# A change to a kernel

A Trainium2 kernel in raw Bass. Each change is traced through the code before it is run; then its result is given, and at the end why.

## The inputs

From the reference program:

~~~python
D_MODEL = 1024
BATCH = 1
SEQ = 1024
DEPTH = 1
CHUNK = 64
LEFT_CHUNKS = 8
BAND = (LEFT_CHUNKS + 1) * CHUNK
D_MIX = D_MODEL
D_ATTN = D_MIX // 2
D_CONV = D_MIX - D_ATTN
HEAD_DIM = 64
N_HEADS = D_ATTN // HEAD_DIM
CONV_GROUPS = 8
CONV_WIDTH = 3
MAX_REL = 128
N_REL = 2 * MAX_REL + 1
D_FF = 2816
N_SUB = 3
FFN_RES = 0.5
EPS = 1e-6
NEG_INF = -1e30
kernel_name = "hybrid_chunked_attn_shortconv_macaron_adaln"
_drawn_inputs = setup_inputs
def setup_inputs(seed: int = 0) -> dict:
    key = jax.random.key(seed)
    ks = jax.random.split(key, 24)
    f32 = jnp.float32
    D, L = D_MODEL, DEPTH
    nrm = lambda k, shape, s: jax.random.normal(k, shape, f32) * s
    return {
        "x": nrm(ks[0], (BATCH, SEQ, D), 1.0),
        "c": nrm(ks[1], (BATCH, D), 1.0),
        "w_ada": nrm(ks[2], (L, D, N_SUB * 3 * D), 0.1 * D ** -0.5),
        "b_ada": nrm(ks[3], (L, N_SUB * 3 * D), 0.01),
        "g_norm": 1.0 + nrm(ks[4], (L, N_SUB, D), 0.02),
        "w_ffn1_in": nrm(ks[5], (L, D, 2 * D_FF), D ** -0.5),
        "w_ffn1_out": nrm(ks[6], (L, D_FF, D), D_FF ** -0.5),
        "w_in": nrm(ks[7], (L, D, 3 * D_ATTN + 3 * D_CONV), D ** -0.5),
        "q_norm_g": 1.0 + nrm(ks[8], (L, HEAD_DIM), 0.02),
        "k_norm_g": 1.0 + nrm(ks[9], (L, HEAD_DIM), 0.02),
        "rel_bias": nrm(ks[10], (L, N_HEADS, N_REL), 0.2),
        "w_conv": nrm(ks[11], (L, CONV_WIDTH, D_CONV), CONV_WIDTH ** -0.5),
        "b_conv": nrm(ks[12], (L, D_CONV), 0.01),
        "g_attn_out": 1.0 + nrm(ks[13], (L, D_ATTN), 0.02),
        "g_conv_out": 1.0 + nrm(ks[14], (L, D_CONV), 0.02),
        "w_out": nrm(ks[15], (L, D_MIX, D), D_MIX ** -0.5),
        "w_ffn2_in": nrm(ks[16], (L, D, 2 * D_FF), D ** -0.5),
        "w_ffn2_out": nrm(ks[17], (L, D_FF, D), D_FF ** -0.5),
        "g_final": 1.0 + nrm(ks[18], (L, D), 0.02),
    }
def setup_inputs(seed=0):
    import zlib
    import numpy as np
    out = dict(_drawn_inputs(seed))
    spreads = {}
    factors = {'q_norm_g': 7.396,
     'k_norm_g': 6.485,
     'b_conv': 8.0,
     'g_attn_out': 105.656,
     'g_conv_out': 117.761,
     'g_final': 24.434,
     'rel_bias': 3.398,
     'w_ffn2_in': 4.925,
     'w_ffn2_out': 4.928}
    for name, (base, spread) in spreads.items():
        noise = np.random.default_rng([zlib.crc32(name.encode()), seed]).standard_normal(out[name].shape)
        drawn = base * np.exp(spread * noise) if base else spread * noise
        out[name] = __import__('jax').numpy.asarray(drawn.astype(out[name].dtype))
    for name, factor in factors.items():
        out[name] = (out[name] * factor).astype(out[name].dtype)
    return out
~~~

## The kernel

This version passes the check below. Parts that the changes do not touch are left out, as marked.

~~~python
from contextlib import ExitStack
import concourse.bass as bass
from concourse import mybir
F32 = mybir.dt.float32
F32R = mybir.dt.float32r
ALU = mybir.AluOpType
ACT = mybir.ActivationFunctionType
P = 128
D = 1024
S = 1024
FF = 2816
HALVES = 2
T = S // HALVES
TT = T // P
KD = D // P
KH = KD // 2
KF = FF // P
DA = D // 2
KA = DA // P
# ... lines 20 to 34 left out
STEPS = 7
OC = (NG + 1) // 2
OQ = STEPS * OC
HW = NG * T
FI = (0, 180)
FO = (74, 254)
MX = (116, 148)
MIX_CHUNKS = 24
# ... lines 43 to 48 left out
GATE0, UP0, GATE1, UP1 = (1, 2), (2, 3), (3, 1), (0, 0)
# ... lines 50 to 54 left out
ADA_TILES = 3 * 3 * KD
ADA_START = 17
NORM_TILES = [KD, KD, KD, KD, KA, KD, KA, KD, KD, KD]
STAT_BANK = (0, 1, 4, 6, 1, 6, 6, 0, 4, 6)
NORM_CONV = (4, 6)
NORM_IN_MIX = (3, 5)
NORM_OF_MIX = (5, 7)
NORM_OF_OUT = ((2, 3), (8, 9))
SM_BADA, SM_GN, SM_GF, SM_QG, SM_KG, SM_WC, SM_BC, SM_GC = 0, 72, 96, 104, 105, 106, 118, 122
SM_COLS = 126
def norm_sq(n):
    return sum(NORM_TILES[2:n])
def norm_acc(n):
    return sum(1 + t for t in NORM_TILES[2:n])
def build(nc, xT, w_ada, c_row, small, w_f1i, w_f1o, w_mix, w_mo, w_f2i, w_f2o, bias_ext, g_attn, out):
# ... lines 70 to 76 left out
    KB = 1024
    x = at("x", HALVES * KD * T, F32, 0)
    R_H = 32 * KB
    h_hi = at("h_hi", KD * T, F32R, R_H)
    h_lo = at("h_lo", KD * T, F32R, R_H + 16 * KB)
# ... lines 82 to 86 left out
    R_T = 192 * KB
    sq = at("sq", T, F32, R_T)
    tmp = at("tmp", T, F32, R_T + 2 * KB)
    acc = at("acc", T, F32, R_T + 4 * KB)
    rstd = at("rstd", HALVES * T, F32, R_T + 6 * KB)
    qsq = at("qsq", T, F32, R_T + 10 * KB)
    qrow = at("qrow", T, F32, R_T + 12 * KB)
    R_S = R_T + 14 * KB
    ident = at("ident", P, F32, R_S)
    sm = at("sm", SM_COLS, F32, R_S + 512)
# ... lines 97 to 105 left out
    rinv = tiny("rinv", 8)
    mhalf = tiny("mhalf", 8)
    one2 = tiny("one2", 3)
# ... lines 109 to 134 left out
    a21 = at("a21", HW, F32, 86 * KB)
    a22 = at("a22", HW, F32, 108 * KB)
# ... lines 137 to 140 left out
    out_sb1 = at("out_sb1", KD * T, F32, R_H + 16 * KB)
# ... lines 142 to 153 left out
    bias = at("bias", 2 * KD * T, F32, R_H)
# ... lines 155 to 160 left out
    def col(t, start, n):
        return t[:, bass.ds(start, n)]
    ctx = ExitStack()
    with ctx:
        pair = [ctx.enter_context(nc.psum_tensor(f"pair{i}", [P, 1024], F32)) for i in range(4)]
        bank = [pair[i // 2][:, (i % 2) * 512:(i % 2 + 1) * 512] for i in range(8)]
# ... lines 167 to 170 left out
        def sem(name):
            return ctx.enter_context(nc.semaphore(name))
# ... lines 173 to 177 left out
        ada_done = sem("ada_done")
# ... lines 179 to 196 left out
        first_mm = sem("first_mm")
# ... lines 198 to 205 left out
        hs_out = sem("hs_out")
        hs_last = sem("hs_last")
        a11_in = [sem(f"a11_in{c}") for c in range(OC)]
        a21_in = [sem(f"a21_in{c}") for c in range(OC)]
        a22_in = [sem(f"a22_in{c}") for c in range(OC)]
# ... lines 211 to 228 left out
        h_hi_done = sem("h_hi_done")
        h_ready = sem("h_ready")
        st_sq = sem("st_sq")
        st_acc = sem("st_acc")
        sq_done = sem("sq_done")
        acc_done = sem("acc_done")
        stat_mm = sem("stat_mm")
        var_done = sem("var_done")
        pow_done = sem("pow_done")
        bc_done = sem("bc_done")
        rstd_done = sem("rstd_done")
# ... lines 240 to 255 left out
        y_tmp = sem("y_tmp")
# ... lines 257 to 276 left out
        oc_mm = sem("oc_mm")
        oa_mm = sem("oa_mm")
# ... lines 279 to 284 stand in the diff
        UNITS = TT * HEADS
        AHEAD = (4, 2)
        H_EARLY, H_LATE = 5, 7
        CONV_STATS, CONV_SPREAD = (5, 6), (7, 8)
# ... lines 289 to 318 left out
        def mod_col(sub, part, k):
            return (3 * sub + part) * KD + k
        def shift(sub, k):
            f = mod_col(sub, 0, k)
            return mod[:, f:f + 1]
        def a_scale(sub, k):
            f = mod_col(sub, 1, k)
            return mod[:, f:f + 1]
# ... lines 327 to 332 stand in the diff
            return (c + 3 - 3 * F) % RING
        def out_slot(F, q):
            return (q + 2 + F) % RING
        def mix_slot(n):
            return (n - MX[0]) % RING
# ... lines 338 to 349 left out
        def xt(half, k):
            return col(x, (half * KD + k) * T, T)
# ... lines 352 to 358 left out
        def stored(F, g):
            return (48 * NG - 16) * F + 48 * (g + 1)
# ... lines 361 to 369 left out
        def _(sp):
# ... lines 371 to 396 left out
            def hid_last(F):
                sp.wait_ge(hid1_done, NG * (F + 1))
                a = (NG - 1) * T
                sp.dma_start(hs[4:6, :, a:a + T].rearrange("b p c -> p b c"),
                             gbuf[(NG - 1) % 2][1][:].rearrange("p (b c) -> p b c", b=2)).then_inc(hs_last, 16)
            def down_load(F, q, dst, c, done):
                w = w_f1o if F == 0 else w_f2o
                a, n = 2 * T * c, out_w(c)
                sp.dma_start(col(dst, a, n), w[q, :, a:a + n]).then_inc(done[c], 16)
            def hid_load(F, m):
                s, c = m // OC, m % OC
                if m >= 2:
                    sp.wait_ge(hid_ready, OQ * F + m - 1)
                a, n = 2 * T * c, out_w(c)
                sp.dma_start(col(raw, m % RAW * CW, n), hs[STEP_HS[s], :, a:a + n]).then_inc(hraw_in[m % RAW], 16)
# ... lines 412 to 415 left out
            def ffn_loads(F):
# ... lines 417 to 463 left out
                for c in range(4, OC):
                    down_load(F, 0, a11, c, a11_in)
                sp.wait_ge(w_ready, n + 7)
                hid_load(F, 1)
                last_ada(5)
                hid_store(F, g - 1)
                sp.wait_ge(w_used, n + 4)
                for c in range(OC):
                    down_load(F, 1, a21, c, a21_in)
                hid_load(F, 2)
                sp.wait_ge(w_used, n + 5)
                for c in range(OC - 1):
                    down_load(F, 3, a22, c, a22_in)
                hid_load(F, 3)
                sp.wait_ge(hs_out, stored(F, g - 1))
                hid_load(F, 4)
                hid_last(F)
                sp.wait_ge(hs_last, 16 * (F + 1))
                hid_load(F, 5)
                sp.wait_ge(w_used, n + 7)
                down_load(F, 3, a22, OC - 1, a22_in)
                for m in range(6, OQ):
                    if m == 8:
                        hid_store(F, g)
                        sp.wait_ge(hs_out, (48 * NG - 16) * (F + 1))
                        if F == 0:
                            sp.wait_ge(ada_done, ADA_TILES)
# ... lines 491 to 575 left out
        def _(pool):
# ... lines 577 to 642 left out
            for mx in range(2):
                b, inn = MX[mx], MIX_CHUNKS
                nrm = NORM_IN_MIX[mx]
# ... lines 646 to 661 left out
                def out_lo(m):
                    n = b + inn + m
                    pool.wait_ge(w_hi_done, n + 1)
                    sl, rs = mix_slot(n) * CW, raw_slot(n) * CW
                    nc.gpsimd.tensor_tensor(col(w_lo, sl, CW), col(raw, rs, CW), col(w_hi, sl, CW).bitcast(F32),
                                            ALU.subtract).then_inc(w_ready, 1)
# ... lines 668 to 713 left out
                for m in range(KD):
                    n = NORM_OF_MIX[mx]
                    pool.wait_ge(sq_done, norm_sq(n) + 1 + m)
                    pool.wait_ge(acc_done, norm_acc(n) + 1 + m)
                    nc.gpsimd.tensor_tensor(acc[:], acc[:], sq[:], ALU.add).then_inc(acc_done, 1)
            power(7)
# ... lines 720 to 725 stand in the diff
                G, n = NG * F + g, in_chunk(F, g, c)
                kind = (KINDS if g else FIRST_KINDS[F])[c]
# ... lines 728 to 754 left out
            def out_hi(F, q):
                s, c = q // OC, q % OC
                n = FO[F] + q
                a, w = 2 * T * c, out_w(c)
                kind = STEP_KINDS[s]
                if kind == "A11":
                    act.wait_ge(a11_in[c], 16 * (F + 1))
                    src = a11
                elif kind == "S1":
                    act.wait_ge(os1_sum, OC * F + c + 1)
                    src = a22
                elif kind == "S2":
                    act.wait_ge(os2_sum, OC * F + c + 1)
                    src = a22
                elif kind == "S4":
                    act.wait_ge(os4_sum, OC * F + c + 1)
                    src = a12
                elif kind == "S3":
                    act.wait_ge(os3_sum, OC * F + c + 1)
                    src = a11
                elif kind == "A22":
                    act.wait_ge(a22_in[c], 32 * (F + 1))
                    src = a22
                else:
                    act.wait_ge(a12_in[c], 32 * (F + 1))
                    src = a12
                act.wait_ge(w_used, n - 3)
                nc.scalar.copy(col(w_hi, out_slot(F, q) * CW, w), col(src, a, w)).then_inc(w_hi_done, 1)
            def hid_hi(F, m):
                s, c = m // OC, m % OC
                w = out_w(c)
                dst, _, o = hid_pos(s, c)
                act.wait_ge(hraw_in[m % RAW], 16 * (OQ * F // RAW + m // RAW + 1))
                if s == 5:
                    act.wait_ge(w_ready, FO[F] + 4 * OC + c + 1)
                elif s == 6:
                    act.wait_ge(w_used, FO[F] + 5 * OC + c + 1)
                elif m < 2:
                    act.wait_ge(w_used, in_chunk(F, NG - 1, 0) + 1)
                elif m < RING:
                    act.wait_ge(w_used, in_chunk(F, NG - 1, 5) + 1)
                else:
                    act.wait_ge(w_used, FO[F] + m - 3)
                nc.scalar.copy(col(dst, o, w), col(raw, m % RAW * CW, w)).then_inc(hid_hi_done, 1)
            def mix_hi(n):
                L = n - MX[0]
                act.wait_ge(raw_in[raw_slot(n)], 16 * (L // RAW + 1))
                act.wait_ge(w_used, n - 3)
                nc.scalar.copy(col(w_hi, mix_slot(n) * CW, CW), col(raw, raw_slot(n) * CW, CW)).then_inc(w_hi_done, 1)
            def square(src, n, t):
                s = norm_sq(n) + t
                a = norm_acc(n) + (1 + t if t else 0)
                if s:
                    act.wait_ge(acc_done, a)
                nc.scalar.activation(sq[:], src, ACT.Square).then_inc(sq_done, 1)
            def spread(n, dst):
                act.wait_ge(bc_done, n + 1)
                nc.scalar.copy(dst, bank[STAT_BANK[n]][:]).then_inc(rstd_done, 1)
            def h_part(inst, m, sub):
                act.wait_ge(h_tmp, KD * inst + m + 1)
                nc.scalar.activation(col(h_hi, m * T, T), tmp[:], ACT.Identity, bias=shift(sub, m)).then_inc(h_hi_done, 1)
            def store(m):
# ... lines 817 to 822 stand in the diff
            def square_first(hf, t):
                s = KD * hf + t
# ... lines 825 to 829 left out
                nc.scalar.activation(col(start_ring, s % START * T, T), xt(hf, t), ACT.Square).then_inc(st_sq, 1)
            def block_hi(F, k):
                act.wait_ge(u1_done, KD * F + k + 1)
                dst = cb_hi(B12, k) if k < KH else cb_hi(B22, k - KH)
                nc.scalar.activation(dst, xt(1, k), ACT.Identity, bias=shift(2 * F, k)).then_inc(cb_hi_done, 1)
            def t1_hi(F, k):
                act.wait_ge(t1_done, KH * F + k + 1)
                nc.scalar.copy(cb_hi(0, k), xt(0, k)).then_inc(cb_hi_done, 1)
            def t2_hi(F, k):
                act.wait_ge(t2_done, KH * F + k + 1)
                nc.scalar.copy(cb_hi(1, k), xt(0, k)).then_inc(cb_hi_done, 1)
# ... lines 841 to 844 left out
            def t4_hi(F, k):
                act.wait_ge(t4_done, KH * F + k + 1)
                act.wait_ge(hs_out, stored(F, 0))
                nc.scalar.copy(cb_hi(4, k), xt(1, KH + k)).then_inc(cb_hi_done, 1)
            def first_silu0(F):
                act.wait_ge(first_mm, 2 * F + 1)
                if F == 0:
                    act.wait_ge(ada_done, ADA_START)
                nc.scalar.activation(gz[0][:], pair[GATE0[F]][:], ACT.Silu).then_inc(silu0_done, 1)
# ... lines 854 to 856 left out
            def copy_s1(F, g):
# ... lines 858 to 861 left out
                if g > 2:
                    act.wait_ge(hs_out, stored(F, g - 2))
                nc.scalar.copy(gbuf[g % 2][0][:], pair[g % 2][:]).then_inc(s1_copy, 1)
            def copy_s5(F, g):
                act.wait_ge(w_used, in_chunk(F, g, 1) + 1)
# ... lines 867 to 873 stand in the diff
                nc.scalar.copy(gbuf[g % 2][1][:], pair[g % 2][:]).then_inc(s2_copy, 1)
# ... lines 875 to 880 left out
            def groups(F):
                for g in range(1, NG):
# ... lines 883 to 910 left out
                    if last:
                        out_hi(F, 2)
                        hid_hi(F, 2)
            def down(F):
# ... lines 915 to 923 stand in the diff
                    if s == 5 and c == 0:
                        for e in range(KH):
                            act.wait_ge(xu_done, 28 * F + 16 + e + 1)
                            square(xt(0, KH + e), n0, KH + e)
                    if s == 5 and c == 3:
                        spread(n0, col(rstd, 0, T))
# ... lines 930 to 935 stand in the diff
                            h_part(1, k, 1)
# ... lines 937 to 947 stand in the diff
            act.wait_ge(small_in, 16)
# ... lines 949 to 952 left out
            spread(0, col(rstd, 0, T))
# ... lines 954 to 980 left out
            for mx in range(2):
                b = MX[mx]
                nrm = NORM_IN_MIX[mx]
# ... lines 984 to 998 left out
                def k_out(i):
# ... lines 1000 to 1002 left out
                    nc.scalar.activation(dst, bank[TT + i].rearrange("p (t c) -> p t c", t=KA), ACT.Identity,
                                         scale=sm[:, SM_KG:SM_KG + 1]).then_inc(qk_done, 1)
# ... lines 1005 to 1059 left out
                def y_square(qt):
# ... lines 1061 to 1063 left out
                    nc.scalar.activation(sq[:], ytok[:], ACT.Square, accum_out=ssum[:]).then_inc(ysq_done, 1)
                def y_split(qt):
# ... lines 1066 to 1071 left out
                    nc.scalar.copy(dst, src).then_inc(ya_hi_done, 1)
                for s in range(AHEAD[mx]):
                    softmax(s)
                for s in range(UNITS):
                    if s + AHEAD[mx] < UNITS:
                        softmax(s + AHEAD[mx])
                    if s < KA:
# ... lines 1079 to 1085 stand in the diff
                    if s % HEADS == 2 and s > HEADS:
                        y_square(s // HEADS - 1)
# ... lines 1088 to 1093 left out
                if mx == 1:
                    for m in range(KH):
                        mix_hi(b + MIX_CHUNKS + KH + m)
                        act.wait_ge(h_tmp, KD * 3 + m + 1)
                        nc.scalar.activation(col(h_hi, m * T, T), xt(0, m), ACT.Identity, bias=shift(2, m))\
                            .then_inc(h_hi_done, 1)
                for m in range(KD):
                    if mx == 0:
                        h_part(2, m, 1)
                    elif m < KH:
                        k = KH + m
                        act.wait_ge(h_tmp, KD * 3 + k + 1)
                        nc.scalar.activation(col(h_hi, k * T, T), xt(0, k), ACT.Identity, bias=shift(2, k))\
                            .then_inc(h_hi_done, 1)
# ... lines 1108 to 1111 left out
                    act.dma_start(xs[mx, :, m * T:(m + 1) * T], xt(mx, m)).then_inc(xs_out, 16)
# ... lines 1113 to 1122 left out
            for k in range(KH):
                t2_hi(1, k)
            first_silu1(1)
# ... lines 1126 to 1133 stand in the diff
            nc.vector.memset(yvar[:], 0.0).then_inc(x_done, CREDIT)
            nc.vector.memset(rrec[:], 0.0).then_inc(hid0_done, CREDIT)
# ... lines 1136 to 1143 left out
            def out_lo(F, q):
                s, c = q // OC, q % OC
                kind = STEP_KINDS[s]
                src = {"A11": a11, "S3": a11, "S1": a22, "S2": a22, "A22": a22}.get(kind, a12)
                a, w, o = 2 * T * c, out_w(c), out_slot(F, q) * CW
                dve.wait_ge(w_hi_done, FO[F] + q + 1)
                nc.vector.tensor_tensor(col(w_lo, o, w), col(src, a, w), col(w_hi, o, w).bitcast(F32),
                                        ALU.subtract).then_inc(w_ready, 1)
            def hid_lo(F, m):
                s, c = m // OC, m % OC
                w = out_w(c)
                hi, lo, o = hid_pos(s, c)
                dve.wait_ge(hid_hi_done, OQ * F + m + 1)
                nc.vector.tensor_tensor(col(lo, o, w), col(raw, m % RAW * CW, w), col(hi, o, w).bitcast(F32),
                                        ALU.subtract).then_inc(hid_ready, 1)
            def mix_lo(n):
                o = mix_slot(n) * CW
                dve.wait_ge(w_hi_done, n + 1)
                nc.vector.tensor_tensor(col(w_lo, o, CW), col(raw, raw_slot(n) * CW, CW),
                                        col(w_hi, o, CW).bitcast(F32), ALU.subtract).then_inc(w_ready, 1)
            def add_square(n, t):
                dve.wait_ge(sq_done, norm_sq(n) + t + 1)
                dve.wait_ge(acc_done, norm_acc(n) + t + 1)
                nc.vector.tensor_tensor(acc[:], acc[:], sq[:], ALU.add).then_inc(acc_done, 1)
            def mean(n):
                width = NORM_TILES[n] * P
                dve.wait_ge(stat_mm, n + 1)
                if n:
                    dve.wait_ge(pow_done, n)
                nc.vector.tensor_scalar(var[:, 0:TT], bank[STAT_BANK[n]][:, 0:TT], 1.0 / width, EPS,
                                        ALU.mult, ALU.add).then_inc(var_done, 1)
                if 1 <= n < 9:
                    nc.vector.memset(acc[:], 0.0).then_inc(acc_done, 1)
            def h_first(inst, m, sub, hf):
                dve.wait_ge(h_ready, KD * inst + m)
                nc.vector.scalar_tensor_tensor(tmp[:], xt(hf, m), a_scale(sub, m), col(rstd, hf * T, T),
                                               ALU.mult, ALU.mult).then_inc(h_tmp, 1)
            def h_second(inst, m, sub):
                dve.wait_ge(h_hi_done, KD * inst + m + 1)
                nc.vector.scalar_tensor_tensor(col(h_lo, m * T, T), tmp[:], shift(sub, m),
                                               col(h_hi, m * T, T).bitcast(F32), ALU.add, ALU.subtract)\
                    .then_inc(h_ready, 1)
            chain = [0]
            def link(ins):
                chain[0] += 1
                ins.then_inc(mod_chain, 1)
                dve.wait_ge(mod_chain, chain[0])
            def modulation(sub, parts, k0=0, k1=KD):
                for part in parts:
                    f, e = mod_col(sub, part, k0), mod_col(sub, part, k1)
                    d, b_ = mod[:, f:e], sm[:, SM_BADA + f:SM_BADA + e]
                    link(nc.vector.tensor_tensor(d, d, b_, ALU.add))
                    if part == 1:
                        lo, hi = sub * KD + k0, sub * KD + k1
                        link(nc.vector.scalar_tensor_tensor(d, d, 1.0, sm[:, SM_GN + lo:SM_GN + hi],
                                                            ALU.add, ALU.mult))
                    if part == 2:
                        w = 1.0 if sub == 1 else 0.5
                        link(nc.vector.tensor_scalar(d, d, 1.0, w, ALU.add, ALU.mult))
# ... lines 1203 to 1282 left out
            def shift_step(F):
                f = mod_col(2 * F, 0, 0)
                link(nc.vector.tensor_tensor(dsh[:, KH * F:KH * (F + 1)], mod[:, f + KH:f + KD], mod[:, f:f + KH],
                                             ALU.subtract))
# ... lines 1287 to 1354 left out
            def down_sums(F, q):
# ... lines 1356 to 1367 left out
                if 0 <= c < OC:
# ... lines 1369 to 1371 left out
                    nc.vector.tensor_tensor(col(a12, a, w), col(a12, a, w), col(a22, a, w), ALU.subtract).then_inc(os4_sum, 1)
                c = q - 16
                if 0 <= c < OC:
                    a, w = 2 * T * c, out_w(c)
                    dve.wait_ge(os2_sum, OC * F + c + 1)
                    nc.vector.tensor_tensor(col(a11, a, w), col(a11, a, w), col(a21, a, w), ALU.subtract).then_inc(os3_sum, 1)
            def x_update(F, s, e):
                half, k = STEP_X[s]
                if e == 0 and s in (0, 1, 2, 5):
                    dve.wait_ge(xl_in[(0, 1, 2, 5).index(s)], 16 * (F + 1))
                if e < KH - 1:
                    dve.wait_ge(fo_done, 3 * STEPS * F + 3 * s + e + 1)
                else:
                    dve.wait_ge(w_used, FO[F] + OC * (s + 1))
                d = xt(half, k + e)
                nc.vector.scalar_tensor_tensor(d, bank[STEP_BANKS[s][e]][:], gate(2 * F, k + e), d,
                                               ALU.mult, ALU.add).then_inc(xu_done, 1)
# ... lines 1389 to 1402 stand in the diff
                        for e in range(KH):
                            add_square(n0, KH + e)
                    if s == 5 and c == 2:
                        mean(n0)
                    if s == 6 and c < KH:
                        add_square(n1, c)
# ... lines 1409 to 1429 stand in the diff
            dve.wait_ge(small_in, 16)
            nc.vector.tensor_scalar(qg[:], sm[:, SM_QG:SM_QG + 1], HD ** -0.5, None, ALU.mult)
            dve.wait_ge(sc_done, 1)
            for t in range(1, KD):
# ... lines 1434 to 1440 left out
            dve.wait_ge(ada_done, KD)
            modulation(0, (0, 1), 0, KH)
            dve.wait_ge(rstd_done, 1)
# ... lines 1444 to 1484 left out
            sums_t2(0)
# ... lines 1486 to 1497 stand in the diff
                nrm = NORM_IN_MIX[mx]
                dve.wait_ge(h_ready, KD * (mx + 2))
                for c in range(4):
                    mix_lo(b + RING + c)
                mean(nrm)
                def qk_mean(i):
# ... lines 1504 to 1509 left out
                    nc.vector.tensor_scalar(qvar[:, o:o + HEADS], qsum[:, o:o + HEADS], 1.0 / HD, EPS,
                                            ALU.mult, ALU.add).then_inc(qvar_done, 1)
# ... lines 1512 to 1536 left out
                for c in range(8):
                    ct = c % 4
# ... lines 1539 to 1548 left out
                    if c >= 4:
# ... lines 1550 to 1553 left out
                        dve.wait_ge(cg_done, KA * mx + ct + 1)
                        dve.wait_ge(w_used, b + MIX_CONV + c + 1)
                        nc.vector.tensor_tensor(ug[:, 2:UW], bank[ct][:], cgt, ALU.mult).then_inc(cv_chain, 1)
                        dve.wait_ge(halo_done, 2 * KA + ct + 1 if mx else 2 * ct + 1)
                        if mx == 0:
                            dve.wait_ge(cv_chain, cv + 1)
                            nc.vector.tensor_copy(halo[:, 2 * ct:2 * ct + 2], ug[:, T:UW]).then_inc(halo_done, 1)
                        dve.wait_ge(cv_chain, cv + 1)
                        nc.vector.tensor_scalar(cgt, ug[:, 2:UW], wc(2, ct), sm[:, SM_BC + ct:SM_BC + ct + 1],
                                                ALU.mult, ALU.add).then_inc(cv_chain, 1)
                        for tap in (1, 0):
                            dve.wait_ge(cv_chain, cv + 3 - tap)
                            nc.vector.scalar_tensor_tensor(cgt, ug[:, tap:tap + T], wc(tap, ct), cgt,
                                                           ALU.mult, ALU.add).then_inc(cv_chain, 1)
                def conv_gate(ct):
                    dve.wait_ge(w_used, b + MIX_CONV + 8 + ct + 1)
                    dve.wait_ge(cv_chain, 4 * (KA * mx + ct) + 4)
                    nc.vector.tensor_tensor(col(yc, ct * T, T), bank[GATE_B[ct]][:], col(cg, ct * T, T), ALU.mult)\
# ... lines 1572 to 1581 stand in the diff
                    g = UNITS * mx + s
                    dve.wait_ge(s_mm, g + 1)
# ... lines 1584 to 1589 left out
                    nc.vector.tensor_tensor_reduce(
                        out=s_buf(mx, s, nb * P), in0=spair(s)[:, 0:nb * P],
                        in1=col(bias, bias_at(mx, h) + bias_cols(mx) - nb * P, nb * P),
                        scale=-1.0, scalar=3e38, op0=ALU.add, op1=ALU.min,
# ... lines 1594 to 1692 left out
                for m in range(KD):
                    if mx == 0:
                        h_first(2, m, 1, 1)
                        h_second(2, m, 1)
# ... lines 1697 to 1699 left out
                    x_out(m)
                    if m % 2:
# ... lines 1702 to 1708 stand in the diff
            in_lo(1, 1, 0)
            sums_t1(1)
# ... lines 1711 to 1713 left out
            sums_t4(1)
            first_hid1(1)
# ... lines 1716 to 1724 stand in the diff
                nc.tensor.matmul(dst, lh, rh, start=first, stop=False)
                nc.tensor.matmul(dst, lh, rl, start=False, stop=False)
                return nc.tensor.matmul(dst, ll, rh, start=False, stop=last)
            def more(dst, lh, ll, rh, rl, first):
                nc.tensor.matmul(dst, lh, rh, start=first, stop=False, skip_group_check=True)
                nc.tensor.matmul(dst, lh, rl, start=False, stop=False, skip_group_check=True)
# ... lines 1731 to 1736 left out
            def start_stats(n):
                pe.wait_ge(st_acc, (KD - 1) * (n + 1))
                for t in range(TT):
                    mm = nc.tensor.matmul(bank[STAT_BANK[n]][:, t:t + 1], acc[:, t * P:(t + 1) * P], one2[:, 0:1],
                                          start=True, stop=True)
                mm.then_inc(stat_mm, 1)
            def norm_stats(n):
                pe.wait_ge(acc_done, norm_acc(n) + 1 + NORM_TILES[n])
                for t in range(TT):
# ... lines 1746 to 1751 stand in the diff
                    r = rinv[:, t:t + 1]
                    src = bass.AP(r.tensor, r.offset, [list(r.ap[0]), [0, P]])
                    mm = nc.tensor.transpose(bank[STAT_BANK[n]][:, t * P:(t + 1) * P], src, ident[:])
                mm.then_inc(bc_done, 1)
# ... lines 1756 to 1761 left out
            def in_mm(kind, par, slot, j, k):
                if kind == "A11":
                    rh, rl = act_tile(h_hi, h_lo, k)
                elif kind == "A12":
                    rh, rl = act_tile(h_hi, h_lo, KH + k)
                else:
# ... lines 1768 to 1774 stand in the diff
                for k in range(KH):
                    if block == "B11":
                        pe.wait_ge(h_ready, 3 * KD * F + k + 1)
                        rh, rl = act_tile(h_hi, h_lo, k)
                    elif block == "B21":
                        pe.wait_ge(h_ready, 3 * KD * F + KH + k + 1)
                        rh, rl = act_tile(h_hi, h_lo, KH + k)
                    elif block == "B12":
                        pe.wait_ge(cb_ready, CBN * F + k + 1)
                        rh, rl = cb_hi(B12, k), cb_lo(B12, k)
                    else:
                        pe.wait_ge(cb_ready, CBN * F + KH + k + 1)
# ... lines 1787 to 1792 stand in the diff
                plain(0, 1, "B11", UP0, True)
                start_stats(1)
                norm_spread(1)
                plain(0, 0, "B12", GATE1, True, True).then_inc(w_used, 1)
                plain(0, 1, "B12", UP1, True, True).then_inc(w_used, 1)
                plain(0, 2, "B21", GATE0, False).then_inc(first_mm, 1)
                plain(0, 3, "B21", UP0, False).then_inc(first_mm, 1)
                plain(0, 2, "B22", GATE1, False, True).then_inc(w_used, 1)
                plain(0, 3, "B22", UP1, False, True).then_inc(w_used, 1)
# ... lines 1802 to 1812 stand in the diff
                plain(1, 2, "B12", UP1, True, True).then_inc(w_used, 1)
                plain(1, 3, "B22", UP1, False, True).then_inc(w_used, 1)
            def early_group(F, g):
                G, n, s = NG * F + g, in_chunk(F, g, 0), seven(F, g)
                for c, kind in enumerate(KINDS):
# ... lines 1818 to 1883 left out
            def down(F):
                n0 = NORM_OF_OUT[F][0]
                for s in range(STEPS):
                    for c in range(OC if s < STEPS - 1 else 2):
                        q = OC * s + c
# ... lines 1889 to 1895 stand in the diff
                            mm = down_mm(F, s, c, m)
# ... lines 1897 to 1899 left out
                        if s == 5 and c == 1:
                            norm_stats(n0)
# ... lines 1902 to 1904 left out
                for m in range(KH):
                    for c in range(2, OC):
                        q = OC * s + c
                        if m == 0:
                            pe.wait_ge(w_ready, FO[F] + q + 1)
                            pe.wait_ge(hid_ready, OQ * F + q + 1)
# ... lines 1911 to 1915 left out
            def mixer(mx):
                b, nin, nrm = MX[mx], MIX_CHUNKS, NORM_IN_MIX[mx]
# ... lines 1918 to 1953 left out
                for c in range(4):
                    by_token(b + MIX_Q, c, 0)
                    if c == 0:
                        pe.wait_ge(v_done, TT * (mx + 1))
# ... lines 1958 to 1964 stand in the diff
                        qk_turn(c - 1)
# ... lines 1966 to 2006 left out
                def value_mm(s):
# ... lines 2008 to 2014 left out
                        pe.wait_ge(yc_done, KA * (mx + 1))
# ... lines 2016 to 2022 stand in the diff
                                              p_buf(mx, s, nb * P)[:, a * P:(a + 1) * P],
# ... lines 2024 to 2098 left out
            for F in range(2):
# ... lines 2100 to 2107 left out
                        group(F, i, e)
                down(F)
# ... lines 2110 to 2116 stand in the diff
    import concourse.bacc as bacc
    from concourse import mybir as mb
    from concourse.bass_utils import run_bass_kernel_spmd
# ... lines 2120 to 2162 left out
~~~

## The check

Each version is built for the chip and then run in the instruction-level simulator with its race detector on. The run must end, and the outputs must be finite and agree with the reference within bounds. A version can fail by a data race, a semaphore race, a deadlock, NaN or inf, wrong values, a read of memory that it has not written, or a refusal by the build. The simulator fills memory that was never written with NaN and refuses most reads of bytes that still belong to an earlier tile.

## Change 1, to the kernel above

~~~diff
--- before.py
+++ after.py
@@ -279,6 +279,8 @@
         xc_done = sem("xc_done")
         out_done = sem("out_done")
         out_stored = sem("out_stored")
+        xg_done = sem("xg_done")
+        out_rest = sem("out_rest")
         block = ctx.enter_context(nc.Block())
         def wc(tap, ct):
             return sm[:, SM_WC + tap * KA + ct:SM_WC + tap * KA + ct + 1]
@@ -327,6 +329,9 @@
         def gate(sub, k):
             f = mod_col(sub, 2, k)
             return mod[:, f:f + 1]
+        FINAL_POOL = (6, 7)
+        def rstd_count(n):
+            return n + 1 - (n >= NORM_CONV[0])
         def in_chunk(F, g, c):
             return FI[F] + (G0 + GC * (g - 1) if g else 0) + c
         def in_slot(F, c):
@@ -720,6 +725,10 @@
             groups(1)
             power(8)
             power(9)
+            pool.wait_ge(rstd_done, rstd_count(9))
+            for i, k in enumerate(FINAL_POOL):
+                pool.wait_ge(xg_done, i + 1)
+                nc.gpsimd.tensor_tensor(col(out_sb1, k * T, T), xt(1, k), col(rstd, T, T), ALU.mult).then_inc(out_rest, 1)
         @block.scalar
         def _(act):
             def in_hi(F, g, c):
@@ -817,6 +826,10 @@
                 act.wait_ge(out_done, m + 1)
                 src = col(out_sb if m < KD else out_sb1, (m % KD) * T, T)
                 act.dma_start(out[m], src).then_inc(out_stored, 16)
+            def store_rest(i):
+                act.wait_ge(out_rest, i + 1)
+                k = FINAL_POOL[i]
+                act.dma_start(out[KD + k], col(out_sb1, k * T, T)).then_inc(out_stored, 16)
             def first_part(m):
                 act.wait_ge(h_tmp, m + 1)
                 nc.scalar.activation(col(h_hi, m * T, T), xt(0, m), ACT.Identity, bias=shift(0, m)).then_inc(h_hi_done, 1)
@@ -867,7 +880,7 @@
                 act.wait_ge(hid1_done, NG * F + g)
                 if g == 1 and F:
                     act.wait_ge(h_ready, 4 * KD)
-                    act.wait_ge(rstd_done, 8)
+                    act.wait_ge(rstd_done, rstd_count(7))
                 nc.scalar.copy(s5[:], pair[2][:]).then_inc(s5_copy, 1)
             def copy_s2(F, g):
                 act.wait_ge(w_used, in_chunk(F, g, 2) + 1)
@@ -915,9 +928,12 @@
                 n0, n1 = NORM_OF_OUT[F]
                 for q in range(OQ):
                     s, c = q // OC, q % OC
-                    if q + 3 < OQ:
+                    if q + 3 < OQ - 1:
                         out_hi(F, q + 3)
                         hid_hi(F, q + 3)
+                    if q + 4 == OQ - 1:
+                        out_hi(F, q + 4)
+                        hid_hi(F, q + 4)
                     if s == 4 and c < KH:
                         act.wait_ge(xu_done, 28 * F + 12 + c + 1)
                         square(xt(0, c), n0, c)
@@ -930,6 +946,10 @@
                     if s == 6 and c < KH:
                         act.wait_ge(xu_done, 28 * F + 20 + c + 1)
                         square(xt(1, KH + c), n1, c)
+                        if F == 1 and KH + c in FINAL_POOL:
+                            k = KH + c
+                            nc.scalar.activation(xt(1, k), xt(1, k), ACT.Identity,
+                                                 scale=sm[:, SM_GF + k:SM_GF + k + 1]).then_inc(xg_done, 1)
                     k = q - (5 * OC + 4)
                     if 0 <= k < KD:
                         if F == 0:
@@ -937,11 +957,10 @@
                         else:
                             store(k)
                 for e in range(KH):
-                    if F == 0 and e == 3:
-                        mix_hi(MX[0])
-                        mix_hi(MX[0] + 1)
                     act.wait_ge(xu_done, 28 * F + 24 + e + 1)
                     square(xt(1, e), n1, KH + e)
+                    if F == 0 and e < 2:
+                        mix_hi(MX[0] + e)
                 if F == 0:
                     mix_hi(MX[0] + 2)
                     mix_hi(MX[0] + 3)
@@ -1079,7 +1098,7 @@
                         conv_square(s)
                     if s in OUT_SPLITS[mx]:
                         mix_hi(b + MIX_CHUNKS + OUT_SPLITS[mx][s])
-                    if s == CONV_SPREAD[mx]:
+                    if mx == 1 and s == CONV_SPREAD[mx]:
                         spread(NORM_CONV[mx], col(rstd, mx * T, T))
                     if s in CONV_SPLIT[mx]:
                         conv_part(CONV_SPLIT[mx].index(s))
@@ -1126,8 +1145,13 @@
             groups(1)
             down(1)
             spread(9, col(rstd, T, T))
-            for m in range(KD, HALVES * KD):
-                store(m)
+            for m in range(3):
+                store(KD + m)
+            store_rest(0)
+            store(KD + 3)
+            store(KD + 4)
+            store_rest(1)
+            store(KD + 5)
             act.wait_ge(out_stored, 16 * HALVES * KD)
         @block.vector
         def _(dve):
@@ -1389,14 +1413,34 @@
             def final(k, hf, dst):
                 nc.vector.scalar_tensor_tensor(col(dst, k * T, T), xt(hf, k), sm[:, SM_GF + k:SM_GF + k + 1],
                                                col(rstd, hf * T, T), ALU.mult, ALU.mult).then_inc(out_done, 1)
+            def modulation_rest(q):
+                if q == 2:
+                    dve.wait_ge(ada_done, ADA_TILES)
+                    modulation(0, (2,))
+                if q == 21:
+                    modulation(1, (0, 1))
+                if q == 22:
+                    modulation(1, (2,))
+                    modulation(2, (0, 1))
+                if q == 23:
+                    modulation(2, (2,))
+                    shift_step(1)
             def down(F):
                 n0, n1 = NORM_OF_OUT[F]
                 for q in range(OQ):
                     s, c = q // OC, q % OC
-                    if q + 3 < OQ:
+                    if c == OC - 1 and s == 4:
+                        for e in range(KH):
+                            x_update(F, s, e)
+                    if q + 3 < OQ - 1:
                         out_lo(F, q + 3)
                         hid_lo(F, q + 3)
+                    if q + 4 == OQ - 1:
+                        out_lo(F, q + 4)
+                        hid_lo(F, q + 4)
                     down_sums(F, q)
+                    if F == 0:
+                        modulation_rest(q)
                     if s == 4 and c < KH:
                         add_square(n0, c)
                     if s == 5 and c == 0:
@@ -1409,21 +1453,21 @@
                     k = q - (5 * OC + 4)
                     if 0 <= k < KD:
                         if k == 0:
-                            dve.wait_ge(rstd_done, n0 + 1)
+                            dve.wait_ge(rstd_done, rstd_count(n0))
                         if F == 0:
                             h_first(1, k, 1, 0)
                             h_second(1, k, 1)
                         else:
                             final(k, 0, out_sb)
-                    if c == OC - 1 and s < STEPS - 1:
+                    if c == OC - 1 and s not in (4, STEPS - 1):
                         for e in range(KH):
                             x_update(F, s, e)
                 for e in range(KH):
-                    if F == 0 and e == 3:
-                        mix_lo(MX[0])
-                        mix_lo(MX[0] + 1)
                     x_update(F, STEPS - 1, e)
-                    add_square(n1, KH + e)
+                    if F == 0 or e < KH - 1:
+                        add_square(n1, KH + e)
+                    if F == 0 and e < 2:
+                        mix_lo(MX[0] + e)
                 if F == 0:
                     mix_lo(MX[0] + 2)
                     mix_lo(MX[0] + 3)
@@ -1486,12 +1530,6 @@
             sums_t3(0)
             sums_t4(0)
             groups(0)
-            dve.wait_ge(ada_done, ADA_TILES)
-            modulation(0, (2,))
-            modulation(1, (0, 1))
-            modulation(1, (2,))
-            modulation(2, (0, 1, 2))
-            shift_step(1)
             down(0)
             for mx in range(2):
                 b = MX[mx]
@@ -1572,10 +1610,14 @@
                         .then_inc(yc_done, 1)
                 def conv_first(ct):
                     g = KA * mx + ct
-                    dve.wait_ge(rstd_done, NORM_CONV[mx] + 1) if ct == 0 else None
+                    if ct == 0 and mx == 0:
+                        dve.wait_ge(bc_done, NORM_CONV[0] + 1)
+                    if ct == 0 and mx == 1:
+                        dve.wait_ge(rstd_done, rstd_count(NORM_CONV[1]))
                     dve.wait_ge(yc_ready, g) if g else None
+                    r = col(rstd, T, T) if mx else bank[STAT_BANK[NORM_CONV[0]]][:]
                     nc.vector.scalar_tensor_tensor(tmp[:], col(yc, ct * T, T), sm[:, SM_GC + ct:SM_GC + ct + 1],
-                                                   col(rstd, mx * T, T), ALU.mult, ALU.mult).then_inc(y_tmp, 1)
+                                                   r, ALU.mult, ALU.mult).then_inc(y_tmp, 1)
                 def scores(s):
                     qt, h = s // HEADS, s % HEADS
                     nb = key_tiles(mx, qt)
@@ -1702,7 +1744,7 @@
                         mix_lo(MX[1] + m // 2) if mx == 0 else in_lo(1, 0, m // 2)
             mean(7)
             dve.wait_ge(xs_out, 16 * HALVES * KD)
-            dve.wait_ge(rstd_done, 8)
+            dve.wait_ge(rstd_done, rstd_count(7))
             blocks(1, 0)
             blocks(1, KH)
             first_hid0(1)
@@ -1716,9 +1758,11 @@
             groups(1)
             down(1)
             mean(9)
-            dve.wait_ge(rstd_done, 10)
+            dve.wait_ge(bc_done, 10)
             for k in range(KD):
-                final(k, 1, out_sb1)
+                if k not in FINAL_POOL:
+                    nc.vector.scalar_tensor_tensor(col(out_sb1, k * T, T), xt(1, k), sm[:, SM_GF + k:SM_GF + k + 1],
+                                                   bank[STAT_BANK[9]][:], ALU.mult, ALU.mult).then_inc(out_done, 1)
         @block.tensor
         def _(pe):
             def passes(dst, lh, ll, rh, rl, first, last):
@@ -1746,6 +1790,16 @@
                     mm = nc.tensor.matmul(bank[STAT_BANK[n]][:, t:t + 1], acc[:, t * P:(t + 1) * P], one2[:, 0:1],
                                           start=True, stop=True)
                 mm.then_inc(stat_mm, 1)
+            def last_stats(n):
+                pe.wait_ge(acc_done, norm_acc(n) + NORM_TILES[n])
+                for t in range(TT):
+                    nc.tensor.matmul(bank[STAT_BANK[n]][:, t:t + 1], acc[:, t * P:(t + 1) * P], one2[:, 0:1],
+                                     start=True, stop=False, skip_group_check=True)
+                pe.wait_ge(sq_done, norm_sq(n) + NORM_TILES[n])
+                for t in range(TT):
+                    mm = nc.tensor.matmul(bank[STAT_BANK[n]][:, t:t + 1], sq[:, t * P:(t + 1) * P], one2[:, 0:1],
+                                          start=False, stop=True, skip_group_check=True)
+                mm.then_inc(stat_mm, 1)
             def norm_spread(n):
                 pe.wait_ge(pow_done, n + 1)
                 for t in range(TT):
@@ -1768,7 +1822,7 @@
                     rh, rl = cb_hi(CB[kind], k), cb_lo(CB[kind], k)
                 return more(in_bank(kind, par, j), *w_block(slot, KH * j + k), rh, rl,
                             k == 0 and kind in ("A11", "S1", "A12"))
-            def plain(F, c, block, to, first, rest=False):
+            def plain(F, c, block, to, first, rest=False, between=None):
                 slot = in_slot(F, c)
                 if not rest:
                     pe.wait_ge(w_ready, FI[F] + c + 1)
@@ -1787,6 +1841,8 @@
                         rh, rl = cb_hi(B22, k), cb_lo(B22, k)
                     for j in range(2):
                         mm = more(bank[2 * to[F] + j][:], *w_block(slot, KH * j + k), rh, rl, first and k == 0)
+                    if between is not None and k == 1:
+                        between()
                 return mm
             def first_group_start():
                 plain(0, 0, "B11", GATE0, True)
@@ -1802,11 +1858,10 @@
             def first_group_mixed():
                 pe.wait_ge(x_done, CREDIT + KD + 4)
                 plain(1, 0, "B11", GATE0, True)
+                plain(1, 1, "B21", GATE0, False).then_inc(first_mm, 1)
                 pe.wait_ge(x_done, CREDIT + 2 * KD)
                 norm_stats(7)
-                plain(1, 1, "B21", GATE0, False).then_inc(first_mm, 1)
-                norm_spread(7)
-                plain(1, 2, "B11", UP0, True)
+                plain(1, 2, "B11", UP0, True, between=lambda: norm_spread(7))
                 plain(1, 3, "B21", UP0, False).then_inc(first_mm, 1)
                 plain(1, 0, "B12", GATE1, True, True).then_inc(w_used, 1)
                 plain(1, 1, "B22", GATE1, False, True).then_inc(w_used, 1)
@@ -1889,7 +1944,7 @@
                         pe.wait_ge(w_ready, FO[F] + q + 1)
                         pe.wait_ge(hid_ready, OQ * F + q + 1)
                         if s == STEPS - 1 and c == 0:
-                            pe.wait_ge(rstd_done, n0 + 1)
+                            pe.wait_ge(rstd_done, rstd_count(n0))
                         for m in range(KH):
                             if c == 0:
                                 bank_free(F, s, m)
@@ -1958,7 +2013,7 @@
                         norm_stats(nrm)
                     if c == 1:
                         norm_spread(nrm)
-                pe.wait_ge(rstd_done, nrm + 1)
+                pe.wait_ge(rstd_done, rstd_count(nrm))
                 for c in range(4):
                     by_token(b + MIX_K, c, 4)
                     if c:
@@ -2016,7 +2071,7 @@
                     if h == 0 and qt >= 2:
                         pe.wait_ge(ya_ready, qg_ - 1)
                     if h == 0 and qt == 1 and mx == 1:
-                        pe.wait_ge(rstd_done, NORM_CONV[mx] + 1)
+                        pe.wait_ge(rstd_done, rstd_count(NORM_CONV[mx]))
                     for a in range(nb):
                         kt = keys_end - nb + a
                         mm = nc.tensor.matmul(y_bank(qt)[:, h * HD:(h + 1) * HD],
@@ -2110,7 +2165,7 @@
                 if F == 0:
                     for mx in range(2):
                         mixer(mx)
-            norm_stats(9)
+            last_stats(9)
             norm_spread(9)
 def kernel(**inputs):
     import numpy as np
~~~

### Trace

1. Hunks in order.
- New semaphores `xg_done`, `out_rest`.
- `FINAL_POOL = (6, 7)` and `rstd_count(n)`, which drops one count from norm 4 on.
- Pool: two products into `out_sb1`, from `xt(1, k)` and `rstd`.
- ACT: `store_rest`; recounted wait in `copy_s5`; the last down chunk split earlier; in-place scaling of `xt(1, 6)` and `xt(1, 7)`; `mix_hi` order; no spread for norm 4; new store order.
- DVE: `modulation_rest` inside `down(0)`; step 4's `x_update` earlier; same early last chunk; `mix_lo` order; last `add_square` of F=1 dropped; `conv_first` reads PSUM bank 1 for mx=0; the final products read bank 6.
- PE: `last_stats`; `between` in `plain`; `first_group_mixed` reordered; recounted waits; `last_stats(9)` replaces `norm_stats(9)`.

2. `rstd_count`. Spreads now exist for norms 0,1,2,3,5,6,7,8,9. Norm 3 gives 4, norm 5 gives 5, norm 6 gives 6, norm 7 gives 7, norm 8 gives 8 and norm 9 gives 9. Each equals the number of spreads up to that one. Every visible recounted wait agrees.

3. Early last chunk. MX[0] - FO[0] = 42 = 7·OC, so OC=6 and OQ=42. At q=37 both engines now do chunks 40 and 41. `out_hi(F, 41)` waits `w_used >= FO + 38`, so PE must have used chunk 37. PE takes c=0 and c=1 of step 6 one at a time, from splits issued at q=33 and q=34. The raw load of m=41 needs `hid_ready` 40, reached by `hid_lo(39)` at q=36. Nothing in that chain waits for chunk 41, so no cycle arises.

4. Step 4's `x_update` at q=29 waits for chunk 29 (`w_used` FO+30). Its split was issued at q=26, so moving `out_lo(32)` behind it cannot block it. ACT's squares at q=24..27 belong to step 3's updates (`12 + c + 1`), made at q=23. Closed.

5. `modulation_rest`. `gate(0, ·)` is first read by `x_update` of step 0 at q=5; part 2 of sub 0 is built at q=2 through `link`. Sub 1 is complete by q=22 and first used by `h_first(1, 0, 1, 0)` at q=34. `shift_step(1)` runs at q=23, after sub 2's shift. SP's wait on `ADA_TILES` at m=8 asks nothing new of DVE in the printed lines. Closed.

6. `mix_hi(116)` after e=0 waits `w_used >= 113`, that is q=38 used. PE's final m loop waits only on `w_ready` and `hid_ready` in the printed lines, all supplied by q=37, so it can proceed while ACT and DVE wait. No deadlock is visible.

7. Norm 4 read straight from bank 1. DVE waits `bc_done >= 5`, so the transposes are complete. Which later PE write takes bank 1 in mixer 0 lies in omitted lines. That hazard remains undecided and cannot carry the verdict.

8. `first_group_mixed`. Norm 7 uses bank 0; `plain(1, 1, ...)` writes GATE0[1]=3, banks 6 and 7; `plain(1, 2, ...)` writes UP0[1]=2, banks 4 and 5. The transposes called between k=1 and k=2 go to bank 0, and bank 0 is first used by GATE1/UP1 after that. The open accumulations are in other banks, so their bits survive.

9. Pool's final tiles. ACT squares `xt(1, 6)`, then scales it in place with `SM_GF + 6`, raising `xg_done`. The square's read and the scaling's write are both on ACT; each element is written at the address it was read from. Pool waits `xg_done` 1, 2 and `rstd_done` 9. Both inputs and the output are in SBUF, legal for Pool. The stores total 8 + 6 + 2 = 16, matching `16 * HALVES * KD`; `store(KD + 5)` needs `out_done` 14 = 8 + 6. Closed.

10. Bank 6 at the end. ACT's `spread(9)` and DVE's products both wait only for `bc_done` 10, then both read bank 6. Could that count as a conflict? On silicon the Trainium skill's "PSUM" page says that a ScalarE read overlapping a VectorE read on one bank and quadrant collides. As plain data it is read against read; whether the detector reports that is not stated. It stays a possible failure.

11. Counts of `last_stats(9)`. `norm_acc(9) + 8` is the memset of acc plus seven adds (t=0..6), since F=1 drops only e=3. `sq_done` at `norm_sq(9) + 8` is the eighth square, in `sq`. That square itself waits `acc_done` `norm_acc(9) + 8`, available. No hang, and `acc` and `sq` are both stable when read.

12. Written bits in `last_stats(9)`. The first loop issues, for t=0..3, a matmul into `bank[6][:, t:t + 1]` with `start=True, stop=False`. Then a second loop issues `start=False, stop=True` into the same four columns. Does the second add to the first? The Trainium skill's "PSUM" page states that a start matmul clears the bits over the entire 2 KiB bank in the quadrants written, not merely its column, and that a non-start matmul overwrites where the bit is clear. All four outputs have 128 partitions, hence all quadrants.
- t=0 start: bit of column 0 set.
- t=1 start: all bits cleared, column 1 set.
- t=2 start: cleared, column 2 set.
- t=3 start: cleared, column 3 set.
The data of columns 0..2 remain, but their bits are clear.
- Second loop, t=0: column 0 is overwritten by the sum of `sq` alone. Same for t=1 and t=2.
- t=3: bit set, so acc plus sq, the full sum.
`skip_group_check=True` on both loops silences the group check.

13. Did the old path have this? `norm_stats` used one `start=True, stop=True` matmul per column with nothing to add afterwards, so cleared bits never mattered. `more` starts in a separate bank for each j. Only `last_stats` opens four groups in one bank and returns to each.

14. Effect. `mean(9)` divides by 1024: tokens of tiles 0..2 in half 1 receive the squares of only one feature tile (k=3) out of eight. Their mean square comes out around an eighth, so the reciprocal root is near 2.8 times too large, varying by token. `rstd` and bank 6 both carry it into all eight output tiles of half 1. The values are finite and positive, so no NaN arises.

15. Weighing. The counts, the orders and the new Pool path close. The unordered ACT and DVE reads of bank 6 are possible trouble, with detection uncertain. The cleared bits in `last_stats(9)` act on every schedule, in program order on PE, and spoil 384 of 1024 tokens far beyond any tolerance. The forecast is finite wrong values.

Verdict before the run: it gives wrong values (chance of passing: 6 in 100).

### Result

The version failed with a data race.

~~~text
PsumBankConflict: PSUM bank conflict (core 0): Activation READ(pair3) and the earlier DVE READ(pair3) both use PSUM bank 6, partitions 0-31, and nothing orders them: the earlier instruction is DVE instruction #1343 and engine Activation is only synchronized with DVE instructions through #1337.
Prior Instruction I-6684 : DVE TensorScalarPtr out=[dt.float32@out_sb1_104_set+2560:[[4096, 128], [1, 512]]] in=[dt.float32@x_49_set+6656:[[8192, 128], [1, 512]], dt.float32@sm_62_set+101:[[126, 128], [1, 1]], dt.float32@pair3_set:[[1024, 128], [1, 512]]] op0=AluOpType.mult reverse0=False op1=AluOpType.mult reverse1=False apply_transpose=False is_tensor_scalar_addr=False is_scalar_tensor_tensor=True is_tensor_tensor_scan=False negate_second_output=False  update:S[out_done]++1
Current Instruction I-3819 : ACT TensorCopy wait:S[bc_done]>=10 out=[dt.float32@rstd_58_set+512:[[1024, 128], [1, 512]]] in=[dt.float32@pair3_set:[[1024, 128], [1, 512]]]  update:S[rstd_done]++1
~~~

## Trying a fix

Step 10 found it: bank 6 is `pair3`'s first half, Activation's read is `spread(9)`, DVE #1343 is the `k == 5` product. DVE must wait for the spread, which Pool also needs. Step 12's cleared bits need each column's pair of matmuls adjacent.

~~~diff
--- before.py
+++ after.py
@@ -1759,5 +1759,5 @@
             down(1)
             mean(9)
-            dve.wait_ge(bc_done, 10)
+            dve.wait_ge(rstd_done, rstd_count(9))
             for k in range(KD):
                 if k not in FINAL_POOL:
@@ -1796,6 +1796,6 @@
                     nc.tensor.matmul(bank[STAT_BANK[n]][:, t:t + 1], acc[:, t * P:(t + 1) * P], one2[:, 0:1],
                                      start=True, stop=False, skip_group_check=True)
-                pe.wait_ge(sq_done, norm_sq(n) + NORM_TILES[n])
-                for t in range(TT):
+                    if t == 0:
+                        pe.wait_ge(sq_done, norm_sq(n) + NORM_TILES[n])
                     mm = nc.tensor.matmul(bank[STAT_BANK[n]][:, t:t + 1], sq[:, t * P:(t + 1) * P], one2[:, 0:1],
                                           start=False, stop=True, skip_group_check=True)
~~~

`rstd_count(9)` is 9, the count `spread(9)` brings, so the six products read bank 6 only after ACT has finished with it; the spread waits on nothing of theirs. In `last_stats` each `sq` matmul follows its own column's start, so a later start clears bits no longer needed. The remaining risk is a fault after the reported point, in the Pool products or the stores, whose counts close at 16. Chance of passing: 88 in 100.

The patched version passed the check.

The pass confirms that ordering DVE's products behind the ACT copy cures the conflict (not run on a chip). It gives up the overlap of the two bank reads and, for columns 1 to 3, the early `acc` matmuls. No run tested the `last_stats` hunk alone. "need each column's pair of matmuls adjacent" is too strong: a start on column 0 alone would also keep the bits.

## Why change 1 failed

The deciding rule is in the Trainium skill's "PSUM" page: two engines in one bank and quadrant at once conflict, reads against reads included. By its measurements overlapping ScalarE and VectorE reads raise an error and mostly return wrong data, so outputs on a chip could be wrong too. Before the change DVE waited for `rstd_done` 10, after the ACT copy, and then read `rstd` in SBUF.

The trace in hindsight. Step 10 found the exact pair but left it as only a possible failure: "As plain data it is read against read; whether the detector reports that is not stated." The text of the check does not name PSUM bank conflicts, but the result reports this one as a data race. Both engines wait on the same `bc_done` count and nothing orders them, so the pair was certain to be unordered. It also precedes the comparison of outputs, so step 15 ranked the faults the wrong way.

Step 12's second fault agrees with the page's written-bits rule. The failing run stopped before values were compared, so its effect was not seen. The patched version finishes each column's sum before the next start clears the bank's bits.

Step 8 has wrong pairs. `GATE0[1]` is 2 (banks 4 and 5) and `UP0[1]` is 3 (banks 6 and 7). Its conclusion stands, since norm 7 uses bank 0.

To carry over. When a change lets a second engine read a PSUM bank directly instead of an SBUF copy, check that the new reader is ordered with every other engine's access to the same bank and quadrant, the copying engine's read included. Rank such an unordered pair ahead of wrong values, which are compared only after the run ends.
